# A change to a kernel

A Trainium2 kernel in raw Bass. Each change is traced through the code before it is run; then its result is given, and at the end why.

## The inputs

From the reference program:

~~~python
D_MODEL = 1024
BATCH = 1
SEQ = 256
DEPTH = 2
N_EVEN = (DEPTH + 1) // 2
N_ODD = DEPTH // 2
EPS = 1e-6
GRID_W = 64
MEM_LEN = 256
MEM_HEADS = 4
MEM_HEAD_DIM = 64
MEM_WIDTH = MEM_HEADS * MEM_HEAD_DIM
NA_HEADS = 12
NA_HEAD_DIM = 64
NA_WIDTH = NA_HEADS * NA_HEAD_DIM
NA_WIN_ROWS = 8
NA_WIN_COLS = 16
NA_QBLOCK = 16
NA_BAND = 32
GLA_HEADS = 4
GLA_DK = 96
GLA_DV = 192
GLA_KW = GLA_HEADS * GLA_DK
GLA_VW = GLA_HEADS * GLA_DV
GLA_GATE_RANK = 16
GLA_GATE_NORM = 16.0
GLA_CHUNK = 64
D_FF = 2816
N_EXPERTS = 8
TOP_K = 2
D_FF_EXPERT = 3584
MOE_BLOCK = 256
MIX_WIDTH = NA_WIDTH + MEM_WIDTH
EVEN_IN = 3 * NA_WIDTH + MEM_WIDTH
ODD_IN = 2 * GLA_KW + 2 * GLA_VW + 2 * GLA_GATE_RANK + MEM_WIDTH
kernel_name = "hybrid_natten_gla_moe_encoder"
_drawn_inputs = setup_inputs
def setup_inputs(seed: int = 0) -> dict:
    key = jax.random.key(seed)
    ks = iter(jax.random.split(key, 32))
    D = D_MODEL
    def nrm(shape, scale):
        return scale * jax.random.normal(next(ks), shape, jnp.float32)
    def gain(shape):
        return 1.0 + nrm(shape, 0.02)
    return {
        "x": nrm((BATCH, SEQ, D), 1.0),
        "mem": nrm((BATCH, MEM_LEN, D), 1.0),
        "even_norm1": gain((N_EVEN, D)),
        "even_w_in": nrm((N_EVEN, D, EVEN_IN), D ** -0.5),
        "even_rpb": nrm((N_EVEN, NA_HEADS, 2 * NA_WIN_ROWS - 1, 2 * NA_WIN_COLS - 1), 0.2),
        "even_w_out": nrm((N_EVEN, MIX_WIDTH, D), MIX_WIDTH ** -0.5),
        "even_norm2": gain((N_EVEN, D)),
        "even_w_gate": nrm((N_EVEN, D, D_FF), D ** -0.5),
        "even_w_up": nrm((N_EVEN, D, D_FF), D ** -0.5),
        "even_w_down": nrm((N_EVEN, D_FF, D), D_FF ** -0.5),
        "odd_norm1": gain((N_ODD, D)),
        "odd_w_in": nrm((N_ODD, D, ODD_IN), D ** -0.5),
        "odd_w_gk_fwd": nrm((N_ODD, GLA_GATE_RANK, GLA_KW), GLA_GATE_RANK ** -0.5),
        "odd_b_gk_fwd": nrm((N_ODD, GLA_KW), 0.1),
        "odd_w_gk_bwd": nrm((N_ODD, GLA_GATE_RANK, GLA_KW), GLA_GATE_RANK ** -0.5),
        "odd_b_gk_bwd": nrm((N_ODD, GLA_KW), 0.1),
        "odd_g_norm": gain((N_ODD, GLA_DV)),
        "odd_w_out": nrm((N_ODD, MIX_WIDTH, D), MIX_WIDTH ** -0.5),
        "odd_norm2": gain((N_ODD, D)),
        "odd_w_router": nrm((N_ODD, D, N_EXPERTS), D ** -0.5),
        "odd_w_gate": nrm((N_ODD, N_EXPERTS, D, D_FF_EXPERT), D ** -0.5),
        "odd_w_up": nrm((N_ODD, N_EXPERTS, D, D_FF_EXPERT), D ** -0.5),
        "odd_w_down": nrm((N_ODD, N_EXPERTS, D_FF_EXPERT, D), D_FF_EXPERT ** -0.5),
        "mem_norm": gain((D,)),
        "w_mem_kv": nrm((D, 2 * MEM_WIDTH), D ** -0.5),
        "final_norm": gain((D,)),
    }
def setup_inputs(seed=0):
    import zlib
    import numpy as np
    out = dict(_drawn_inputs(seed))
    spreads = {}
    factors = {'even_norm1': 2.964,
     'odd_b_gk_fwd': 17.678,
     'mem_norm': 8.0,
     'final_norm': 21.973,
     'even_norm2': 5.982,
     'odd_w_gk_fwd': 7.024,
     'odd_w_gk_bwd': 8.0,
     'odd_b_gk_bwd': 8.0,
     'odd_g_norm': 59.508,
     'odd_norm2': 8.0,
     'odd_norm1': 2.762}
    for name, (base, spread) in spreads.items():
        noise = np.random.default_rng([zlib.crc32(name.encode()), seed]).standard_normal(out[name].shape)
        drawn = base * np.exp(spread * noise) if base else spread * noise
        out[name] = __import__('jax').numpy.asarray(drawn.astype(out[name].dtype))
    for name, factor in factors.items():
        out[name] = (out[name] * factor).astype(out[name].dtype)
    return out
~~~

## The kernel

This version passes the check below. Parts that the changes do not touch are left out, as marked.

~~~python
from contextlib import ExitStack
import concourse.bass as bass
from concourse import mybir
ALU = mybir.AluOpType
ACT = mybir.ActivationFunctionType
F32 = mybir.dt.float32
F32R = mybir.dt.float32r
I32 = mybir.dt.int32
U32 = mybir.dt.uint32
AX_X = mybir.AxisListType.X
P = 128
D = 1024
T = 256
TT = T // P
KD = D // P
# ... lines 16 to 25 left out
KW, VW = GH * DK, GH * DV
# ... lines 27 to 34 left out
CUT = 3
# ... lines 36 to 38 left out
FC = 512
# ... lines 40 to 62 left out
BY_TOKEN = [(t, n) for t in range(TT) for n in range(2)]
# ... lines 64 to 74 left out
    (a, i, _), (b, k, _) = found
# ... lines 76 to 124 left out
def build(nc, col, tables, shifts, x, mem, gains, rpb, gate_aug, g_norm, router, mem_kv, even_in, even_out,
          even_gate, even_up, even_down, odd_in, odd_out, exp_gate, exp_up, exp_down, out):
    with ExitStack() as ctx:
        def sb(name, shape, dt=F32):
            return ctx.enter_context(nc.sbuf_tensor(name, shape, dt))
        def sem(name):
            return ctx.enter_context(nc.semaphore(name))
        ps = ctx.enter_context(nc.psum_tensor("ps", [P, 8, 512], F32))
# ... lines 133 to 136 left out
        xn = sb("xn", [P, TT, D])
        xt_both = sb("xt_both", [P, KD, 2 * T], F32R)
        xt_hi, xt_lo = xt_both[:, :, 0:T], xt_both[:, :, T:2 * T]
        hT_hi = sb("hT_hi", [P, 2, 512], F32R)
        hT_lo = sb("hT_lo", [P, 2, 512], F32R)
        gain = sb("gain", [P, D])
# ... lines 143 to 147 left out
        rstd = sb("rstd", [P, 6 * TT])
        gain_of = sb("gain_of", [P, 5 * KD])
# ... lines 150 to 220 left out
        xn_flat = xn[:].rearrange("p t d -> p (t d)")
# ... lines 222 to 227 left out
        pick = take(TT * P).rearrange("p (t s) -> p t s", t=TT)
# ... lines 229 to 234 left out
        gx_hi, gx_lo = xt_hi[:, :, 0:P], xt_lo[:, :, 0:P]
        y_rows = arena[:, r_at + D:r_at + 2 * D]
        row_pick = xt_both[:, 0:TT, P:2 * P]
        y_hi, y_lo = xt_both[:, 2:4, :], xt_both[:, 4:6, :]
# ... lines 239 to 245 left out
                at += HALF * halves
            return pieces
        def cum_ps(d):
            return ps[0:DK, 6 - 2 * d:8 - 2 * d, :].rearrange("p b (n c) -> p (b n) c", c=CH)
        def mixed(pair, p):
            return pair[0][:, p, :] if p < 4 else pair[1][:, (p - 4) // 2, T * (p % 2):T * (p % 2 + 1)]
        def turn_ps(i, b):
# ... lines 253 to 258 stand in the diff
            return ps[:, bank, :].rearrange("p (k t) -> p k t", k=2)[:, :, tokens]
        def out_ps(first_bank, c, t):
            return ps[:, 4 + (first_bank + 2 * c + t) % 4, :]
        top[0] = r_at
        def by_expert():
            return take(TT * E).rearrange("p (t e) -> p t e", t=TT)
        h_turned = arena[:, 0:KD * T].rearrange("p (k t) -> p k t", k=KD)
        r_logit, r_cand, r_rest, r_mask, r_past, r_place = (by_expert() for _ in range(6))
# ... lines 267 to 270 left out
        r_m1, r_m2, r_idx, r_gap, r_gap_exp, r_w1 = (take(TT) for _ in range(6))
# ... lines 272 to 279 left out
        landed = [sem(f"landed_{r}") for r in range(RAW)]
        moe_land = [sem(f"moe_land_{q}") for q in range(MOE_SEMS)]
        hi_ready, lo_ready, slot_done = sem("hi_ready"), sem("lo_ready"), sem("slot_done")
        tables_in, rpb_in, mem_in, x_in, gain_in, gains_in, early_in = (
            sem("tables_in"), sem("rpb_in"), sem("mem_in"), sem("x_in"), sem("gain_in"), sem("gains_in"), sem("early_in"))
        gnorm_in, router_in, gate_w_in, stored = (
            sem("gnorm_in"), sem("router_in"), sem("gate_w_in"), sem("stored"))
        half_ready, zT_ones, at_zeroed = sem("half_ready"), sem("zT_ones"), sem("at_zeroed")
        sumsq_ready, eps_added, rstd_ready, gains_turned, gains_ready = (
            sem("sumsq_ready"), sem("eps_added"), sem("rstd_ready"), sem("gains_turned"), sem("gains_ready"))
        xn_ready = [sem(f"xn_ready_{t}") for t in range(TT)]
        turned, xt_hi_ready, xt_lo_ready = sem("turned"), sem("xt_hi_ready"), sem("xt_lo_ready")
        kv_copied_a, kv_copied_v = sem("kv_copied_a"), sem("kv_copied_v")
        rp_zeroed, rp_parts, bias_mm, bias_ready = sem("rp_zeroed"), sem("rp_parts"), sem("bias_mm"), sem("bias_ready")
        in0_copied_a, in0_copied_v = sem("in0_copied_a"), sem("in0_copied_v")
        scores_done, scores_max, probs_exp, probs_ready, probs_turned, probsT_ready, heads_done = (
            sem("scores_done"), sem("scores_max"), sem("probs_exp"), sem("probs_ready"),
            sem("probs_turned"), sem("probsT_ready"), sem("heads_done"))
        root_spread, root_kept, ff_scaled = sem("root_spread"), sem("root_kept"), sem("ff_scaled")
        mix_hi, mix_lo, out_bank, out_added = sem("mix_hi"), sem("mix_lo"), sem("out_bank"), sem("out_added")
        ff_rest, ff_sum, ff_silu, ff_hid, ff_hi, ff_lo, ff_bank, ff_added = (
            sem("ff_rest"), sem("ff_sum"), sem("ff_silu"), sem("ff_hid"), sem("ff_hi"), sem("ff_lo"), sem("ff_bank"), sem("ff_added"))
        in1_copied_a, in1_copied_v = sem("in1_copied_a"), sem("in1_copied_v")
        root1_spread, root1_kept, rstd2_ready, qm1_ready = (
            sem("root1_spread"), sem("root1_kept"), sem("rstd2_ready"), sem("qm1_ready"))
        gk_zeroed, zT_ready, gate_done, gate_abs, gate_exp, gate_ln, gate_ready = (
            sem("gk_zeroed"), sem("zT_ready"), sem("gate_done"), sem("gate_abs"), sem("gate_exp"),
            sem("gate_ln"), sem("gate_ready"))
        cum_done, blast_ready, decay_ready, exps_done, diff_ready, qk_ready = (
            sem("cum_done"), sem("blast_ready"), sem("decay_ready"),
# ... lines 310 to 315 stand in the diff
        sgn_ready, o_turned = sem("sgn_ready"), sem("o_turned")
        rt_ready, h_turns, h_copied_a, h_copied_v = (
            sem("rt_ready"), sem("h_turns"), sem("h_copied_a"), sem("h_copied_v"))
        dve_own = sem("dve_own")
        logits_done, gap_ready, gap_exp, masks_ready, ranks_done, units_ready = (
            sem("logits_done"), sem("gap_ready"), sem("gap_exp"), sem("masks_ready"),
            sem("ranks_done"), sem("units_ready"))
        silu_ready, hid_ready, hid_turned, hT_hi_ready, hT_lo_ready = (
            sem("silu_ready"), sem("hid_ready"), sem("hid_turned"), sem("hT_hi_ready"), sem("hT_lo_ready"))
        pick_ready, gathered, gx_hi_ready, gx_lo_ready = (
            sem("pick_ready"), sem("gathered"), sem("gx_hi_ready"), sem("gx_lo_ready"))
        slots_cleared, row_ids_in, slots_ready, slots_kept, slots_in = (
            sem("slots_cleared"), sem("row_ids_in"), sem("slots_ready"), sem("slots_kept"), sem("slots_in"))
        y_half, y_ready, slot_known, h_kept, pool_turn2 = (
            sem("y_half"), sem("y_ready"), sem("slot_known"), sem("h_kept"), sem("pool_turn2"))
        pool_turn, rows_kept, rows_known, rows_in = (
            sem("pool_turn"), sem("rows_kept"), sem("rows_known"), sem("rows_in"))
        y_hi_ready, y_lo_ready, y_spread, h_summed = (
            sem("y_hi_ready"), sem("y_lo_ready"), sem("y_spread"), sem("h_summed"))
        h_back = [sem(f"h_back_{t}") for t in range(TT)]
# ... lines 336 to 338 left out
        def _(sp):
            def put(n, src):
                if n >= RAW:
                    sp.wait_ge(lo_ready, n - RAW + 1)
                k, width = src.shape[1], src.shape[2]
                sp.dma_start(raw[:, n % RAW, 0:k * width].rearrange("p (k n) -> p k n", k=k),
                             src).then_inc(landed[n % RAW], 16)
# ... lines 346 to 348 left out
            def next_gain(i):
                sp.dma_start(gain[:], gains[i:i + 1, :].partition_broadcast(P)).then_inc(gain_in, 16)
            sp.dma_start(mem_sb, mem.rearrange("(t p) d -> p t d", p=P)).then_inc(mem_in, 16)
            sp.dma_start(cst[:, 0:EARLY], tables[:, 0:EARLY]).then_inc(early_in, 16)
            sp.dma_start(gain_rows, gains[0:5, :].rearrange("g (k p) -> (g k) p", p=P)).then_inc(gains_in, 16)
            put(0, mem_kv.rearrange(kp, p=P)[:, 0:4, :])
            sp.dma_start(h[:], x.rearrange("(t p) d -> p t d", p=P)).then_inc(x_in, 16)
            put(1, mem_kv.rearrange(kp, p=P)[:, 4:8, :])
            sp.dma_start(shift, shifts).then_inc(rpb_in, 16)
            sp.wait_ge(rp_zeroed, 1)
            for q in range(0, P, 32):
                sp.dma_start(rp_a[q:q + RPB_C], rpb).then_inc(rpb_in, 16)
            halves(S_IN0, even_in, 512 * IN0_BLOCKS[0], 512)
            sp.dma_start(cst[:, EARLY:], tables[:, EARLY:]).then_inc(tables_in, 16)
            sp.dma_start(rt_sb[:], router.rearrange(kp, p=P)).then_inc(router_in, 16)
            at_unused, at_ids = col["unused"][0], col["row_ids"][0]
            sp.dma_start(slots_by_unit, tables[:, at_unused:at_unused + 2 * UCOLS].rearrange("p (u w) -> p u w", w=2)
                         ).then_inc(slots_cleared, 16)
            sp.dma_start(slot_pair[:].rearrange("p j t w -> p (j t w)"), tables[:, at_ids:at_ids + 4 * TT]
                         ).then_inc(row_ids_in, 16)
            sp.dma_start(gnb, g_norm.partition_broadcast(P)).then_inc(gnorm_in, 16)
# ... lines 370 to 374 left out
            for c in range(FF_N + 1):
# ... lines 376 to 379 left out
                    put(ff_slot("down", c - 1), d3[:, 2 * (c - 1):2 * c, :])
                if c == 3:
                    sp.wait_ge(gk_zeroed, 1)
                    for d in range(2):
                        cols = slice(KW * d, KW * (d + 1))
                        sp.dma_start(gk_w[RANK * d:RANK * (d + 1), cols], gate_aug[0:RANK, cols]).then_inc(gate_w_in, 16)
                    sp.dma_start(gk_w[2 * RANK:2 * RANK + 1, :], gate_aug[RANK:RANK + 1, :]).then_inc(gate_w_in, 16)
            for i, (c0, width) in enumerate(IN1_COLS):
# ... lines 388 to 395 stand in the diff
                src = {}
                for c in range(NC):
                    for half in range(2):
                        cols = slice(FC * c, FC * (c + 1))
                        src[moe_slot("gate", c, half)] = wg[:, 4 * half:4 * half + 4, cols]
                        src[moe_slot("up", c, half)] = wu[:, 4 * half:4 * half + 4, cols]
                        src[moe_slot("down", c, half)] = wd[:, 4 * c + 2 * half:4 * c + 2 * half + 2, :]
                for j in range(count):
                    if first_unit and j < MOE_AHEAD + 1:
                        if j == RAW:
                            sp.wait_ge(o_turned, 3)
                        if j < RAW or j == MOE_AHEAD:
                            sp.wait_ge(lo_ready, S_MOE + (j - RAW if j < RAW else j - MOE_AHEAD) + 1)
                    else:
                        sp.wait_ge(lo_ready, base + (S_MOE + j - MOE_AHEAD + 1))
                    pieces = moe_raw(j)
                    k = src[j].shape[1] // len(pieces)
                    for i, (_, dst) in enumerate(pieces):
                        sp.dma_start(dst.rearrange("p (k n) -> p k n", k=k),
                                     src[j][:, k * i:k * (i + 1), :]).then_inc(moe_land[j % MOE_SEMS], 16)
            expert_loads(0, 0, first_unit=True)
            with sp.Fori(1, E) as u:
                expert_loads(u * UNIT_SLOTS, u)
            sp.wait_ge(units_ready, 1)
            n_more = sp.value_load(unit_i[0:1, 0:1], min_val=0, max_val=3)
            for i in range(MAX_UNITS - E):
                with sp.If(n_more > i):
                    e = sp.value_load(unit_i[0:1, 1 + i:2 + i], min_val=0, max_val=E - 1)
                    expert_loads((E + i) * UNIT_SLOTS, e)
            for t in range(TT):
                sp.wait_ge(xn_ready[t], 6)
            next_gain(5)
            sp.wait_ge(h_kept, (n_more + (E - 1)) * 16 + 16 * (TT + 1))
            for t in range(TT):
                sp.dma_start(h[:, t, :], h_rows[P * t:P * (t + 1), :]).then_inc(h_back[t], 16)
            for n in range(2):
                for t in range(TT):
                    cols = slice(512 * n, 512 * (n + 1))
                    sp.wait_ge(xn_ready[t], (8 if t == 0 else 6) + n + 1)
                    sp.dma_start(out[P * t:P * (t + 1), cols], xn[:, t, cols]).then_inc(stored, 16)
            sp.wait_ge(stored, 16 * 2 * TT)
        @block.scalar
        def _(act):
            cut = [0]
            def high_to(last):
                while cut[0] <= last:
# ... lines 442 to 449 left out
                    act.activation(w_hi[:, n % CUT, 0:w], raw[:, n % RAW, 0:w], ACT.Copy).then_inc(hi_ready, 1)
# ... lines 451 to 454 left out
            def mean_squares(i, src, pieces):
                for t, n in pieces:
                    cols = slice(512 * n, 512 * (n + 1))
                    act.activation(xn[:, t, cols], src[:, t, cols], ACT.Square, scale=float(D) ** -0.5,
                                   accum_out=ss[:, TT * i + t, n:n + 1]).then_inc(sumsq_ready, 1)
            def turned_high(i):
                for b in range(4):
                    act.wait_ge(turned, 4 * i + b + 1)
                    for k in (2 * b, 2 * b + 1):
                        ins = act.activation((memT_hi if i == 0 else xt_hi)[:, k, :],
                                             turn_ps(i, b)[:, T * (k % 2):T * (k % 2 + 1)], ACT.Copy,
                                             scale=gain_of[:, KD * i + k:KD * i + k + 1])
                    ins.then_inc(xt_hi_ready, 1)
            def norm(i, src, tokens):
                for t in tokens:
                    k = TT * i + t
                    act.wait_ge(rstd_ready, k + 1)
                    for n in range(2):
                        cols = slice(512 * n, 512 * (n + 1))
                        act.activation(xn[:, t, cols], src[:, t, cols], ACT.Copy,
                                       scale=rstd[:, k:k + 1]).then_inc(xn_ready[t], 1)
            def exps(m):
                for a in range(2):
# ... lines 478 to 481 left out
                    for t in range(TT):
                        src = ps[:, 2 + a, T * t:T * (t + 1)] if PAIRS0[m] >= 6 else s_a[:, a, t, :]
                        act.activation(s_a[:, a, t, :], src, ACT.Exp, bias=stat[:, n, t, 0:1],
                                       accum_out=stat[:, n, t, 1:2]).then_inc(probs_exp, 1)
            def probs_high(m, a):
# ... lines 487 to 490 left out
                act.activation(pT_a[:, a].rearrange("p j q -> p (j q)"), ps[:, 4, :], ACT.Copy).then_inc(probsT_ready, 1)
            def mixed_high(m):
                act.wait_ge(heads_done, 2 * m + 2)
                act.activation(mixed((xt_hi, hT_hi), PAIRS0[m]), ps[:, 5, 0:T], ACT.Copy).then_inc(mix_hi, 1)
# ... lines 495 to 506 left out
            for b in range(2):
                act.activation(mkT[:, b, :], ps[:, 4 + b, 0:T], ACT.Copy).then_inc(kv_copied_a, 1)
            def in0_copy(b):
                act.wait_ge(slot_done, S_IN0 + 2 * b + 2)
                c = IN0_BLOCKS[b]
                src = ps[:, 0, :]
                if c < 3:
                    dst, src = qkT[:, 4 * c:4 * c + 2, :], src.rearrange("p (i t) -> p i t", i=2)
                elif c == 3:
                    dst = v0[:, 0, 0:512]
                else:
                    dst, src = v0[:, :, 512:768], src.rearrange("p (t n) -> p t n", t=TT)
                act.activation(dst, src, ACT.Copy, scale=float(HEAD) ** -0.5 if c < 2 else 1.0).then_inc(in0_copied_a, 1)
# ... lines 520 to 551 left out
            def second_part(dst, bank):
                act.activation(dst.rearrange("p (j t) -> p j t", j=2), ps[:, bank:bank + 2, T:2 * T],
                               ACT.Copy).then_inc(ff_rest, 1)
            for c in range(FF_N):
# ... lines 556 to 561 left out
                if c == 0:
                    act.wait_ge(root_spread, 1)
                    act.activation(root_row, ps[:, 4, 0:T], ACT.Copy).then_inc(root_kept, 1)
# ... lines 565 to 573 left out
                act.activation(hT_hi[:, c % 2, :], hid[:, c % 2, :], ACT.Copy).then_inc(ff_hi, 1)
# ... lines 575 to 586 left out
            act.activation(root1_row, ps[:, 6, 0:T], ACT.Copy).then_inc(root1_kept, 1)
            products(I_Q + 1)
            act.activation(qg[0:DK, 0:2, :], pair_of(qg, 0), ACT.Copy, scale=float(DK) ** -0.5).then_inc(in1_copied_a, 1)
# ... lines 590 to 592 left out
            for i in range(4):
                g = glog[:, i // 2, i % 2, :]
                act.wait_ge(gate_abs, i + 1)
                act.activation(g, g, ACT.Exp, scale=-1.0).then_inc(gate_exp, 1)
# ... lines 597 to 601 left out
            act.activation(kg[0:DK, 0:2, :], pair_of(kg, 2), ACT.Copy).then_inc(in1_copied_a, 1)
# ... lines 603 to 605 left out
            for d in range(2):
                for dst, sign in ((qe, 1.0), (ke, -1.0)):
                    act.activation(dst[0:DK, d].rearrange("p (n c) -> p n c", c=CH), cum_ps(d), ACT.Exp,
                                   scale=sign).then_inc(exps_done, 1)
                act.activation(decay[0:DK, d], blast[0:DK, d], ACT.Exp).then_inc(decay_ready, 1)
            def gates_silu(c):
                products(I_G + 2 * c + 1)
                for t in range(TT):
                    ins = act.activation(sg[:, t, 384 * c:384 * (c + 1)], ps[:, 2 * c + t, 0:384], ACT.Silu,
                                         scale=rstd[:, 3 * TT + t:3 * TT + t + 1])
                ins.then_inc(in1_copied_a, 1)
            gates_silu(0)
            for d in range(2):
                act.wait_ge(kd_turned, 2 * d + 2)
                act.activation(kdt[:, d], ps[:, 4 + 2 * d:6 + 2 * d, 0:KW], ACT.Copy).then_inc(kdt_ready, 1)
# ... lines 621 to 629 left out
            def mem1_probs(p):
                for i in (16 + 2 * p, 17 + 2 * p):
# ... lines 632 to 634 left out
                    act.activation(pT_b[:, i % 2].rearrange("p j q -> p (j q)"), ps[:, 6 + i % 2, :],
                                   ACT.Copy).then_inc(probsT_ready, 1)
            def mem1_high(p):
                act.wait_ge(heads_done, 18 + 2 * p)
                act.activation(hT_hi[:, 0, T * p:T * (p + 1)], ps[:, 3, 0:T], ACT.Copy).then_inc(mix_hi, 1)
# ... lines 640 to 647 left out
            act.activation(v1[:, 0, 0:384], ps[:, 0, 0:384], ACT.Copy, scale=rstd2[:, 0:1]).then_inc(in1_copied_a, 1)
# ... lines 649 to 653 left out
            act.activation(v1[:, 0, 384:768], ps[:, 2, 0:384], ACT.Copy, scale=rstd2[:, 0:1]).then_inc(in1_copied_a, 1)
            mem1_high(1)
            high_to(I_V + 3 + CUT)
            def heads_high(b):
                act.wait_ge(o_turned, b + 1)
                act.activation(xt_hi[:, 2 * b:2 * b + 2, :],
                               ps[:, b, :].rearrange("p (k t) -> p k t", k=2), ACT.Copy).then_inc(mix_hi, 1)
            for i in range(GH):
# ... lines 662 to 664 left out
                for t in range(TT):
# ... lines 666 to 668 left out
                    act.activation(junk[:, k % 2, :], o_ps(i, t), ACT.Square, scale=rstd[:, 3 * TT + t:3 * TT + t + 1],
# ... lines 670 to 672 left out
            def h_copy(turns, dst, src):
                act.wait_ge(h_turns, turns)
                act.activation(dst, src, ACT.Copy).then_inc(h_copied_a, 1)
# ... lines 676 to 679 left out
            h_copy(1, h_turned[:, 0:2, :], turned_ps(0, slice(0, T)))
            high_to(S_OUT1 + 2 + CUT)
            act.wait_ge(out_added, 4 + 3)
            mean_squares(4, h, [(0, 1)])
            for t in range(TT):
                cols = slice(P * t, P * (t + 1))
                h_copy(2 + t, h_turned[:, 4:6, cols], turned_ps(2, cols))
# ... lines 687 to 705 stand in the diff
                    j, n = done[0], S_MOE + done[0]
                    so_far, per_unit = moe_landed(j)
                    act.wait_ge(moe_land[j % MOE_SEMS],
                                u * per_unit + (so_far + (per_unit if j >= UNIT_SLOTS else 0)))
                    act.wait_ge(slot_done, u * UNIT_SLOTS + (n - CUT + 1))
                    for at, src in moe_raw(j):
                        ins = act.activation(w_hi[:, n % CUT, at:at + src.shape[1]], src, ACT.Copy)
# ... lines 713 to 718 left out
            def rest_of_unit(u, last):
                done = [moe_slot("gate", 0, 1) + CUT + 1]
                end = UNIT_SLOTS - 1 if last else UNIT_SLOTS - 1 + CUT
                def hT_high(i):
# ... lines 723 to 725 left out
                    act.activation(hT_hi[:, i % 2, :], ps[:, 4, :], ACT.Copy).then_inc(hT_hi_ready, 1)
# ... lines 727 to 742 left out
                for n in range(2):
# ... lines 744 to 748 left out
                    if last:
                        act.activation(y_hi[:, n, :], ps[:, 5 + n, :], ACT.Copy,
                                       scale=slot_wt[:, 0:1]).then_inc(y_hi_ready, 1)
                    else:
                        act.activation(y_rows[:, 512 * n:512 * (n + 1)], ps[:, 5 + n, :], ACT.Copy,
                                       scale=slot_wt[:, 0:1]).then_inc(y_ready, 1)
# ... lines 755 to 765 left out
            act.wait_ge(xn_ready[0], 8)
            act.wait_ge(rstd_ready, 5 * TT + 1)
            for n in range(2):
                cols = slice(512 * n, 512 * (n + 1))
                act.activation(xn[:, 0, cols], xn[:, 0, cols], ACT.Copy,
                               scale=rstd[:, 5 * TT:5 * TT + 1]).then_inc(xn_ready[0], 1)
        @block.gpsimd
        def _(pool):
# ... lines 774 to 776 left out
            def inverse_root(i):
                for t in range(TT):
                    k = TT * i + t
                    pool.wait_ge(eps_added, k + 1)
                    pool.tensor_tensor(rstd[:, k:k + 1], ss[:, k, 0:1], mhalf[:, 0:1], ALU.pow
                                       ).then_inc(rstd_ready, 1)
# ... lines 783 to 786 left out
            pool.wait_ge(rstd_ready, 6)
# ... lines 788 to 794 left out
            for i in range(GH):
                pool.wait_ge(o_squared, TT * (i + 1))
                k = slice(TT * i, TT * (i + 1))
                pool.tensor_scalar(gss[:, 1, k], gss[:, 0, k], 1.0 / DV, EPS, ALU.mult, ALU.add).then_inc(o_ms, 1)
# ... lines 799 to 804 left out
            for b in range(TT + 1):
                pool.wait_ge(xn_ready[b % TT], 6)
                nc.gpsimd.dma_start(xn_rows[P * b:P * (b + 1), :], xn[:, b % TT, :]).then_inc(rows_kept, 16)
# ... lines 808 to 834 left out
        def _(dve):
# ... lines 836 to 842 left out
            def low_to(last):
                while cut[0] <= last:
# ... lines 845 to 847 left out
                    dve.tensor_tensor(w_lo[:, n % CUT, 0:w], raw[:, n % RAW, 0:w],
                                      w_hi[:, n % CUT, 0:w].bitcast(F32), ALU.subtract).then_inc(lo_ready, 1)
# ... lines 850 to 856 left out
                    dve.wait_ge(sumsq_ready, 4 * i + pieces.index((t, 1)) + 1)
                    dve.tensor_scalar(ss[:, k, 0:1], ss[:, k, 0:1], ss[:, k, 1:2], EPS, ALU.add,
                                      ALU.add).then_inc(eps_added, 1)
            def norm(i, src, tokens):
                for t in tokens:
                    k = TT * i + t
                    dve.wait_ge(rstd_ready, k + 1)
                    for n in range(2):
# ... lines 865 to 878 stand in the diff
                    hi, lo = (memT_hi, memT_lo) if i == 0 else (xt_hi, xt_lo)
                    for k in (2 * b, 2 * b + 1):
                        ins = dve.scalar_tensor_tensor(lo[:, k, :], turn_ps(i, b)[:, T * (k % 2):T * (k % 2 + 1)],
                                                       gain_of[:, KD * i + k:KD * i + k + 1], hi[:, k, :].bitcast(F32),
                                                       ALU.mult, ALU.subtract)
                    ins.then_inc(xt_lo_ready, 1)
            def scores_shifted(m):
                for a in range(2):
# ... lines 887 to 900 left out
            def probs_scaled(m):
                for a in range(2):
# ... lines 903 to 906 left out
                    for t in range(TT):
                        dve.tensor_scalar(s_a[:, a, t, :], s_a[:, a, t, :], stat[:, n, t, 2:3], None,
                                          ALU.mult).then_inc(probs_ready, 1)
            def mixed_low(m):
                dve.wait_ge(mix_hi, m + 1)
                p = PAIRS0[m]
                dve.tensor_tensor(mixed((xt_lo, hT_lo), p), ps[:, 5, 0:T], mixed((xt_hi, hT_hi), p).bitcast(F32),
                                  ALU.subtract).then_inc(mix_lo, 1)
# ... lines 915 to 921 left out
            def h_copy(turns, dst, src):
                dve.wait_ge(h_turns, turns)
                dve.tensor_copy(dst, src).then_inc(h_copied_v, 1)
# ... lines 925 to 934 left out
            dve.tensor_copy(gain_of[:], ps[:, 7, 0:5 * KD]).then_inc(gains_ready, 1)
# ... lines 936 to 950 left out
            for q in (64, 96):
                r0 = DR0 - q // 32 % 2
                dve.wait_ge(rp_parts, q // 32 + 1)
                dve.tensor_tensor(rp_cut[q:q + 32], rp_a[q:q + 32, :, r0:r0 + NDR], rp_cut[q:q + 32].bitcast(F32),
                                  ALU.subtract).then_inc(rp_parts, 1)
# ... lines 956 to 958 left out
            def in0_copy(b):
                dve.wait_ge(slot_done, S_IN0 + 2 * b + 2)
                c = IN0_BLOCKS[b]
                src = ps[:, 1, :].rearrange("p (i t) -> p i t", i=2)
# ... lines 963 to 968 left out
                else:
                    dve.tensor_copy(qkT[:, 4 * c + 2:4 * c + 4, :], src).then_inc(in0_copied_v, 1)
# ... lines 971 to 994 left out
            dve.tensor_tensor(rt_gained[:], rt_sb[:], gain_of[:, 4 * KD:5 * KD].unsqueeze(2).broadcast_to([P, KD, E]),
                              ALU.mult).then_inc(rt_ready, 1)
# ... lines 997 to 1094 left out
            def mem1_norm(p):
                for i in (16 + 2 * p, 17 + 2 * p):
# ... lines 1097 to 1099 left out
                    for t in range(TT):
                        dve.tensor_scalar(s_b[:, i % 3, t, :], s_b[:, i % 3, t, :], stat[:, i, t, 2:3], None,
                                          ALU.mult).then_inc(probs_ready, 1)
            def mem1_low(p):
                dve.wait_ge(mix_hi, 9 + p)
                dve.tensor_tensor(hT_lo[:, 0, T * p:T * (p + 1)], ps[:, 3, 0:T],
                                  hT_hi[:, 0, T * p:T * (p + 1)].bitcast(F32), ALU.subtract).then_inc(mix_lo, 1)
# ... lines 1107 to 1117 left out
            ins.then_inc(sgn_ready, 1)
# ... lines 1119 to 1123 left out
            dve.tensor_scalar(v1[:, 1, 0:384], ps[:, 1, 0:384], rstd2[:, 1:2], None, ALU.mult).then_inc(in1_copied_v, 1)
# ... lines 1125 to 1128 left out
            dve.tensor_scalar(v1[:, 1, 384:768], ps[:, 0, 0:384], rstd2[:, 1:2], None, ALU.mult).then_inc(in1_copied_v, 1)
            mem1_low(1)
            def o_norm(i):
                c = slice(DV * i, DV * (i + 1))
                dve.wait_ge(o_rstd, i + 1)
                for t in range(TT):
                    dve.scalar_tensor_tensor(o1[:, t, c], o_ps(i, t), gss[:, 2, TT * i + t:TT * i + t + 1],
                                             sg[:, t, c], ALU.mult, ALU.mult).then_inc(o_ready, 1)
# ... lines 1137 to 1140 left out
            for i in range(GH):
# ... lines 1142 to 1170 left out
                if i >= 1:
                    dve.wait_ge(sgn_ready, 1)
                    o_norm(i - 1)
            for b in range(3):
# ... lines 1175 to 1177 left out
                dve.tensor_tensor(xt_lo[:, 2 * b:2 * b + 2, :], ps[:, b, :].rearrange("p (k t) -> p k t", k=2),
                                  xt_hi[:, 2 * b:2 * b + 2, :].bitcast(F32), ALU.subtract).then_inc(mix_lo, 1)
# ... lines 1180 to 1196 left out
            def first_of_largest(src, m, cand, idx, onehot):
                mark(dve.tensor_reduce(m, src, AX_X, ALU.max))
                settle()
                mark(dve.tensor_tensor(cand, src, over_e(m), ALU.is_equal))
                settle()
                mark(dve.scalar_tensor_tensor(cand, cand, -100.0, over_t(i8), ALU.mult, ALU.add))
# ... lines 1203 to 1211 left out
            mark(dve.scalar_tensor_tensor(r_rest, r_one1, NEG, r_logit, ALU.mult, ALU.add))
# ... lines 1213 to 1215 left out
            mark(dve.tensor_tensor(r_gap, r_m2, r_m1, ALU.subtract))
            settle()
            dve.wait_ge(rstd_ready, 5 * TT)
            dve.tensor_tensor(r_gap, r_gap, rstd[:, 4 * TT:5 * TT], ALU.mult).then_inc(gap_ready, 1)
# ... lines 1220 to 1225 left out
            dve.tensor_tensor(slot_pair[:, 1, :, 1], r_gap_exp, slot_pair[:, 0, :, 1], ALU.mult).then_inc(slots_ready, 1)
            dve.wait_ge(ranks_done, 1)
            dve.wait_ge(masks_ready, 1)
            mark(dve.scalar_tensor_tensor(r_cand, ps[:, 1, 0:TT * E].rearrange("p (t e) -> p t e", t=TT), 1.0,
                                          r_mask, ALU.add, ALU.mult))
            settle()
            mark(dve.tensor_scalar(u_slot, r_cand, -1.0, None, ALU.add))
            settle()
            for t in range(TT):
                k = 4 * TT + t
                dve.tensor_scalar(pick[:, t, :], iota, u_slot[:, t, 0:1], rstd[:, k:k + 1], ALU.is_equal, ALU.mult
# ... lines 1237 to 1246 stand in the diff
            mark(dve.tensor_tensor_scan(r_number, const("ones")[:, 0:E], r_over, 0.0, ALU.mult, ALU.add))
            settle()
            for j in range(3):
                mark(dve.scalar_tensor_tensor(r_sel[:, j, :], r_number, float(j + 1), r_over,
                                              ALU.is_equal, ALU.mult))
            settle()
            mark(dve.tensor_tensor(r_prod, r_sel, i8.unsqueeze(1).broadcast_to([P, 3, E]), ALU.mult))
            mark(dve.tensor_copy(unit_f[:, 0:1], r_number[:, E - 1:E]))
            settle()
# ... lines 1256 to 1269 stand in the diff
                    dve.wait_ge(hi_ready, u * UNIT_SLOTS + (n + 1))
                    for at, src in moe_raw(done[0]):
                        cols = slice(at, at + src.shape[1])
                        ins = dve.tensor_tensor(w_lo[:, n % CUT, cols], src,
                                                w_hi[:, n % CUT, cols].bitcast(F32), ALU.subtract)
                    ins.then_inc(lo_ready, 1)
                    done[0] += 1
            def hidden_product(u, j0, c):
                dve.wait_ge(slot_done, u * UNIT_SLOTS + (S_MOE + j0 + moe_slot("up", c, 1) + 1))
# ... lines 1279 to 1287 stand in the diff
            settle()
            mark(dve.tensor_scalar(r_shift, r_shift, float(E - 2), float(P), ALU.add, ALU.mult))
            settle()
            mark(dve.tensor_tensor(r_past, r_past, over_t(r_shift), ALU.mult))
            settle()
            mark(dve.tensor_tensor(r_place, r_place, r_past, ALU.add))
            settle()
            mark(dve.tensor_tensor(r_prods, r_one, r_place.unsqueeze(1).broadcast_to([P, 2, TT, E]), ALU.mult))
# ... lines 1296 to 1301 left out
            low_unit(0, begun, up_end)
# ... lines 1303 to 1305 left out
            def rest_of_unit(u, last):
                done = [up_end + 1]
                end = UNIT_SLOTS - 1 if last else UNIT_SLOTS - 1 + CUT
                def hT_low(i):
                    dve.wait_ge(hT_hi_ready, u * NC + (i + 1))
                    dve.tensor_tensor(hT_lo[:, i % 2, :], ps[:, 4, :], hT_hi[:, i % 2, :].bitcast(F32),
                                      ALU.subtract).then_inc(hT_lo_ready, 1)
                for c in range(1, NC):
                    low_unit(u, done, min(moe_slot("gate", c, 1) + CUT, end))
                    hT_low(c - 1)
                    if c < NC - 1:
                        low_unit(u, done, moe_slot("up", c, 1) + CUT)
# ... lines 1318 to 1337 left out
                low_unit(u, done, UNIT_SLOTS - 2)
                hT_low(NC - 1)
                if last:
                    low_unit(u, done, end)
                else:
                    gather_low(u + 1, 0)
                    low_unit(u, done, UNIT_SLOTS - 1)
                    gather_low(u + 1, 1)
                    low_unit(u, done, end)
                    low_unit(u, done, UNIT_SLOTS + up_end)
# ... lines 1348 to 1350 left out
            rest_of_unit(n_more + (E - 1), True)
            for n in range(2):
                dve.wait_ge(y_hi_ready, n + 1)
                dve.scalar_tensor_tensor(y_lo[:, n, :], ps[:, 5 + n, :], slot_wt[:, 0:1], y_hi[:, n, :].bitcast(F32),
                                         ALU.mult, ALU.subtract).then_inc(y_lo_ready, 1)
            for t in range(TT):
                dve.wait_ge(h_back[t], 16)
            for q, (t, n) in enumerate(BY_HALF):
# ... lines 1359 to 1365 stand in the diff
                dve.tensor_tensor(xn[:, 0, cols], h[:, 0, cols], gain[:, cols], ALU.mult).then_inc(xn_ready[0], 1)
            dve.wait_ge(rstd_ready, 5 * TT + 2)
            for n in range(2):
                cols = slice(512 * n, 512 * (n + 1))
                dve.scalar_tensor_tensor(xn[:, 1, cols], h[:, 1, cols], rstd[:, 5 * TT + 1:5 * TT + 2], gain[:, cols],
                                         ALU.mult, ALU.mult).then_inc(xn_ready[1], 1)
        @block.tensor
        def _(pe):
# ... lines 1374 to 1382 left out
            xt = (xt_hi, xt_lo)
            hT = (hT_hi, hT_lo)
            def turn(i):
                norms = i if i < 2 else i - 1
                for t in range(TT):
                    for k in range(KD):
                        if k % 4 == 0:
                            pe.wait_ge(xn_ready[t], 2 * norms + k // 4 + 1)
                        o = T * (k % 2) + P * t
                        ins = pe.transpose(ps[:, k // 2, o:o + P], xn[:, t, P * k:P * (k + 1)], ident)
# ... lines 1393 to 1398 left out
            def project(n0, groups, fresh=None, bank_done=None, halves=range(2), before_last=None, second=(),
                        left=tokens_of, last_in=0):
                for half in halves:
# ... lines 1402 to 1406 left out
                    for g, (dst, form, tok, cols) in enumerate(groups):
# ... lines 1408 to 1477 left out
            pe.transpose(ps[:, 7, 0:5 * KD], gain_rows, ident[0:5 * KD, 0:5 * KD]).then_inc(gains_turned, 1)
# ... lines 1479 to 1811 left out
            def router_products(t, ks, copied):
                pe.wait_ge(h_copied_a, copied)
                pe.wait_ge(h_copied_v, copied)
                for k in ks:
                    ins = pe.matmul(ps[:, t, 0:E], h_turned[:, k, tok[t]], rt_gained[:, k, :],
                                    start=(k == 0), stop=(k == KD - 1))
# ... lines 1818 to 1820 left out
                for t in range(TT):
                    router_products(t, range(0, 4), 1)
                turn_h(0, range(4, 8), 4 + 3).then_inc(h_turns, 1)
            project_out(0, range(2), fresh=[(mix_lo, 12), (mix_lo, 13)], before_last=lambda: turn_heads(2))
            project_out(1, range(1))
            turn_h(0, range(0, 4), 4 + 1)
            turn_h(1, range(0, 4), 4 + 2).then_inc(h_turns, 1)
            project_out(1, range(1, 2), before_last=first_of_router, last_in=1)
# ... lines 1829 to 1848 stand in the diff
            pe.wait_ge(units_ready, 1)
            n_more = pe.value_load(unit_i[0:1, 0:1], min_val=0, max_val=3)
            gx = (gx_hi, gx_lo)
            def unit(u, last):
                def cut_slot(j, k):
                    pe.wait_ge(lo_ready, u * UNIT_SLOTS + (S_MOE + j + 1))
                    return [a[:, (S_MOE + j) % CUT, :].rearrange("p (k n) -> p k n", k=k) for a in (w_hi, w_lo)]
                def hidden(kind, c):
                    for half in range(2):
                        if kind == "gate" and c == 0:
                            pe.wait_ge(gx_lo_ready, u * 2 + (half + 1))
                        w = cut_slot(moe_slot(kind, c, half), 4)
                        for k4 in range(4):
                            k = 4 * half + k4
                            ins = mul3(ps[:, 2 * (c % 2) + (kind == "up"), :], part(gx, k), part(w, k4),
                                       k == 0, k == KD - 1)
# ... lines 1865 to 1887 left out
                def turn_rows(u, b):
# ... lines 1889 to 1892 left out
                    ins.then_inc(gathered, 1)
# ... lines 1894 to 1960 left out
~~~

## The check

Each version is built for the chip and then run in the instruction-level simulator with its race detector on. The run must end, and the outputs must be finite and agree with the reference within bounds. A version can fail by a data race, a semaphore race, a deadlock, NaN or inf, wrong values, a read of memory that it has not written, or a refusal by the build. The simulator fills memory that was never written with NaN and refuses most reads of bytes that still belong to an earlier tile.

## Change 1, to the kernel above

~~~diff
--- before.py
+++ after.py
@@ -253,6 +253,8 @@
             return ps[:, b + 2 if i == 2 else b, :]
         def out0_ps(c, t):
             return ps[:, (0, 1, 6, 7)[2 * c + t], :]
+        def pair_ps(k):
+            return ps[:, (2, 5, 3, 6)[k // 2], P * (k % 2):P * (k % 2 + 1)]
         def o_ps(i, t):
             return ps[:, 6 + i % 2, DV * t:DV * (t + 1)]
         def turned_ps(bank, tokens):
@@ -310,6 +312,7 @@
             sem("exps_done"), sem("diff_ready"), sem("qk_ready"))
         kd_exp, kd_ready, kd_turned, kdt_ready = (
             sem("kd_exp"), sem("kd_ready"), sem("kd_turned"), sem("kdt_ready"))
+        first_gathered, first_hi = sem("first_gathered"), sem("first_hi")
         state_done, states_ready, at_done, at_ready, o_done, o_squared, o_ms, o_rstd, o_ready = (
             sem("state_done"), sem("states_ready"), sem("at_done"), sem("at_ready"), sem("o_done"),
             sem("o_squared"), sem("o_ms"), sem("o_rstd"), sem("o_ready"))
@@ -388,8 +391,6 @@
                 halves(S_IN1 + 2 * i, odd_in, c0, width)
             for c in range(2):
                 halves(S_OUT1 + 2 * c, odd_out, 512 * c, 512)
-            sp.wait_ge(sgn_ready, 1)
-            next_gain(4)
             def expert_loads(base, e, count=UNIT_SLOTS, first_unit=False):
                 wg, wu, wd = (w[bass.ds(e, 1)].rearrange("e (k p) f -> p (e k) f", p=P)
                               for w in (exp_gate, exp_up, exp_down))
@@ -687,19 +688,26 @@
             act.wait_ge(out_added, 4 + 4)
             mean_squares(4, h, [(1, 1)])
             high_to(S_MOE - 1 + CUT)
+            norm(4, h, range(1))
             act.wait_ge(gap_ready, 1)
             act.activation(r_gap_exp, r_gap, ACT.Exp).then_inc(gap_exp, 1)
+            norm(4, h, range(1, TT))
             def gather_high(v, b):
                 act.wait_ge(gathered, v * 2 + (b + 1))
-                act.activation(gx_hi[:, 4 * b:4 * b + 4, :],
-                               ps[:, 2 + b, :].rearrange("p (k t) -> p k t", k=4),
-                               ACT.Copy).then_inc(gx_hi_ready, 1)
-            for b in range(2):
-                act.wait_ge(gathered, b + 1)
                 for k in range(4 * b, 4 * b + 4):
                     ins = act.activation(gx_hi[:, k, :], ps[:, 2 + b, P * (k % 4):P * (k % 4 + 1)], ACT.Copy,
                                          scale=gain_of[:, 4 * KD + k:4 * KD + k + 1])
                 ins.then_inc(gx_hi_ready, 1)
+            def gained_high(k):
+                return act.activation(gx_hi[:, k, :], pair_ps(k), ACT.Copy,
+                                      scale=gain_of[:, 4 * KD + k:4 * KD + k + 1])
+            for b in range(2):
+                act.wait_ge(first_gathered, b + 1)
+                gained_high(4 * b)
+                gained_high(4 * b + 1).then_inc(first_hi, 1)
+                act.wait_ge(gathered, b + 1)
+                gained_high(4 * b + 2)
+                gained_high(4 * b + 3).then_inc(gx_hi_ready, 1)
             act.wait_ge(units_ready, 1)
             def high_unit(u, done, last):
                 while done[0] <= last:
@@ -865,14 +873,6 @@
                         cols = slice(512 * n, 512 * (n + 1))
                         dve.tensor_scalar(xn[:, t, cols], src[:, t, cols], rstd[:, k:k + 1], None, ALU.mult
                                           ).then_inc(xn_ready[t], 1)
-            def norm_gained(i, src):
-                dve.wait_ge(gain_in, 16 * (i - 3))
-                for t, n in BY_TOKEN:
-                    cols = slice(512 * n, 512 * (n + 1))
-                    k = TT * i + t
-                    dve.wait_ge(rstd_ready, k + 1)
-                    dve.scalar_tensor_tensor(xn[:, t, cols], src[:, t, cols], rstd[:, k:k + 1], gain[:, cols],
-                                             ALU.mult, ALU.mult).then_inc(xn_ready[t], 1)
             def turned_low(i):
                 for b in range(4):
                     dve.wait_ge(xt_hi_ready, 4 * i + b + 1)
@@ -1237,10 +1237,11 @@
                                   ).then_inc(pick_ready, 1)
             def gather_low(v, b):
                 dve.wait_ge(gx_hi_ready, v * 2 + (b + 1))
-                dve.tensor_tensor(gx_lo[:, 4 * b:4 * b + 4, :],
-                                  ps[:, 2 + b, :].rearrange("p (k t) -> p k t", k=4),
-                                  gx_hi[:, 4 * b:4 * b + 4, :].bitcast(F32), ALU.subtract
-                                  ).then_inc(gx_lo_ready, 1)
+                for k in range(4 * b, 4 * b + 4):
+                    ins = dve.scalar_tensor_tensor(gx_lo[:, k, :], ps[:, 2 + b, P * (k % 4):P * (k % 4 + 1)],
+                                                   gain_of[:, 4 * KD + k:4 * KD + k + 1], gx_hi[:, k, :].bitcast(F32),
+                                                   ALU.mult, ALU.subtract)
+                ins.then_inc(gx_lo_ready, 1)
             dve.wait_ge(ranks_done, 2)
             mark(dve.tensor_scalar(r_over, ps[:, 0, 0:E], float(P), None, ALU.is_gt))
             settle()
@@ -1256,14 +1257,18 @@
             mark(dve.tensor_reduce(unit_f[:, 1:4], r_prod, AX_X, ALU.add))
             settle()
             dve.tensor_copy(unit_i[:], unit_f).then_inc(units_ready, 1)
+            def gained_low(k):
+                return dve.scalar_tensor_tensor(gx_lo[:, k, :], pair_ps(k),
+                                                gain_of[:, 4 * KD + k:4 * KD + k + 1], gx_hi[:, k, :].bitcast(F32),
+                                                ALU.mult, ALU.subtract)
+            for b in range(2):
+                dve.wait_ge(first_hi, b + 1)
+                gained_low(4 * b)
+                gained_low(4 * b + 1)
+                dve.wait_ge(gx_hi_ready, b + 1)
+                gained_low(4 * b + 2)
+                gained_low(4 * b + 3).then_inc(gx_lo_ready, 1)
             low_to(S_MOE - 1 + CUT)
-            for b in range(2):
-                dve.wait_ge(gx_hi_ready, b + 1)
-                for k in range(4 * b, 4 * b + 4):
-                    ins = dve.scalar_tensor_tensor(gx_lo[:, k, :], ps[:, 2 + b, P * (k % 4):P * (k % 4 + 1)],
-                                                   gain_of[:, 4 * KD + k:4 * KD + k + 1], gx_hi[:, k, :].bitcast(F32),
-                                                   ALU.mult, ALU.subtract)
-                ins.then_inc(gx_lo_ready, 1)
             def low_unit(u, done, last):
                 while done[0] <= last:
                     n = S_MOE + done[0]
@@ -1279,9 +1284,8 @@
                 dve.wait_ge(silu_ready, u * NC + ((NC if j0 else 0) + c + 1))
                 dve.tensor_tensor(hid[:, c % 2, :], silu_sb[:, c % 2, :], ps[:, 2 * (c % 2) + 1, :],
                                   ALU.mult).then_inc(hid_ready, 1)
-            norm_gained(4, h)
             begun = [CUT]
-            low_unit(0, begun, 1 + CUT)
+            low_unit(0, begun, 3 + CUT)
             mark(dve.tensor_tensor(r_shift, r_number, i8, ALU.subtract))
             mark(dve.tensor_scalar(r_past, u_slot, float(P) - 0.5, None, ALU.is_gt))
             mark(dve.scalar_tensor_tensor(r_place, over_t(i8), float(P), u_slot, ALU.mult, ALU.add))
@@ -1359,7 +1363,7 @@
                 dve.wait_ge(y_spread, q + 1)
                 hs = h[:, t, 512 * n:512 * (n + 1)]
                 dve.tensor_tensor(hs, hs, ps[:, q, :], ALU.add).then_inc(h_summed, 1)
-            dve.wait_ge(gain_in, 16 * 2)
+            dve.wait_ge(gain_in, 16)
             for t in range(TT):
                 cols = slice(512 * t, 512 * (t + 1))
                 add_eps(5, BY_HALF, range(t, t + 1))
@@ -1829,20 +1833,24 @@
             router_products(0, range(4, 8), 2)
             turn_h(1, range(4, 8), 4 + 4).then_inc(h_turns, 1)
             router_products(1, range(4, 8), 3).then_inc(logits_done, 1)
-            for _ in range(9):
-                pe.matmul(ps[:, 4, :], xt_hi[:, 0, 0:P], xt_both[:, 0, :], start=True, stop=True)
+            def unread_products(count):
+                for _ in range(count):
+                    pe.matmul(ps[:, 4, :], xt_hi[:, 0, 0:P], xt_both[:, 0, :], start=True, stop=True)
+            unread_products(12)
             pe.wait_ge(masks_ready, 1)
             before, ones = const("before"), const("ones")
             pe.matmul(ps[:, 1, 0:E], before, r_mask[:, 0, :], start=True, stop=True)
             for dst, second in ((ps[:, 1, E:2 * E], before), (ps[:, 0, 0:E], ones)):
                 pe.matmul(dst, ones, r_mask[:, 0, :], start=True, stop=False)
                 pe.matmul(dst, second, r_mask[:, 1, :], start=False, stop=True).then_inc(ranks_done, 1)
+            unread_products(4)
             def gather(b):
                 pe.wait_ge(pick_ready, 2)
                 for k in range(4 * b, 4 * b + 4):
                     for t in range(TT):
-                        ins = pe.matmul(ps[:, 2 + b, P * (k % 4):P * (k % 4 + 1)], h[:, t, P * k:P * (k + 1)],
-                                        pick[:, t, :], start=(t == 0), stop=(t == 1))
+                        ins = pe.matmul(pair_ps(k), h[:, t, P * k:P * (k + 1)], pick[:, t, :], start=(t == 0), stop=(t == 1))
+                    if k % 4 == 1:
+                        ins.then_inc(first_gathered, 1)
                 ins.then_inc(gathered, 1)
             for b in range(2):
                 gather(b)
~~~

### Trace

1. Hunks in order.
- `pair_ps(k)`: k 0,1 in bank 2, k 2,3 in bank 5, k 4,5 in bank 3, k 6,7 in bank 6.
- New semaphores `first_gathered`, `first_hi`.
- SP loses `sp.wait_ge(sgn_ready, 1)` and `next_gain(4)`.
- ACT gains `norm(4, h, ...)` twice (writes `xn`, reads `h`, `rstd[:, 8:10]`, increments `xn_ready`); `gather_high` scales by `gain_of`; the first gather is read in pairs.
- DVE loses `norm_gained`.
- DVE `gather_low` becomes four `scalar_tensor_tensor` per bank.
- DVE first `gx_lo` loop uses `pair_ps` and moves ahead of `low_to(S_MOE - 1 + CUT)`.
- DVE drops the call `norm_gained(4, h)`; `low_unit(0, begun, 3 + CUT)`.
- DVE final wait becomes `gain_in, 16`.
- PE: 12 plus 4 unread matmuls into bank 4; `gather` writes `pair_ps(k)` and increments `first_gathered`.

2. `gain_in`. Before: `next_gain(4)` gave 16, `next_gain(5)` gave 32; the waits were `16 * (4 - 3)` = 16 and 32. Now `next_gain(5)` is the only printed call, so 16 names that one DMA. `next_gain(4)`, which stood behind it, goes too, and `next_gain(5)` stands behind the waits for `xn_ready` 6, so dropping the `sgn_ready` wait frees no overwrite of `gain`. Did that wait also hold back the expert loads behind it? Load j < RAW waits for `lo_ready` at `S_MOE + (j - RAW) + 1`, the low part of one of the last six slots before `S_MOE`, which DVE produces in `low_to` calls before the router code; `j == RAW` waits for `o_turned` 3. The `sgn_ready` increment stands earlier in DVE's in-order queue only if those calls follow line 1117; they are left out.

3. `xn_ready` counts. The removed `norm_gained` gave 2 per token, taking 4 to 6. ACT `norm` gives 2 per token as well: `for n in range(2): ... then_inc(xn_ready[t], 1)`. POOL waits for 6, SP for 6, then 9 and 10 for t = 0 and 7 and 8 for t = 1. The totals are unchanged, and each wait for 6 needs both increments from the single producer.

4. ACT writes `xn` twice now: `mean_squares(4, h, [(1, 1)])` writes `xn[:, 1, 512:1024]` as junk, and `norm` writes it again. Is the second write ordered? `norm` waits `rstd_ready` k + 1 = 9 for t = 0 and 10 for t = 1. POOL increments that after `eps_added`, which DVE increments after `sumsq_ready` at `4 * i + pieces.index((t, 1)) + 1`, an increment attached to the square itself. So both squares of token t have completed. The read of `h` follows `out_added` 7 and 8, already waited on by ACT. Closed by `act.wait_ge(rstd_ready, k + 1)`.

5. Can the new ACT waits form a cycle? DVE waits `rstd_ready, 5 * TT` = 10 before it increments `gap_ready`, so values 9 and 10 depend on nothing ACT does after `mean_squares`. `rstd_ready` 9 precedes `gap_ready` in the chain; `norm` for t = 1 finds 10 already met.

6. Arithmetic. `xn` rows now hold h·rstd without the gain; `gather_high` and `gather_low` both multiply by `gain_of[:, 32 + k]`, inside the 40 columns. With features on partitions this equals the former pre-multiplied value. The first gather uses `pick`, which carries `rstd`, as before. The operands are one PSUM tensor, one SBUF pointer scalar and one SBUF tensor, all from partition 0; the Trainium skill, PSUM — Partial Sum Buffer, allows one PSUM tensor input on VectorE.

7. First gather by hand. b = 0: k 0,1 into bank 2, `first_gathered` 1; k 2,3 into bank 5, `gathered` 1. b = 1: k 4,5 into bank 3, `first_gathered` 2; k 6,7 into bank 6, `gathered` 2. `ins` at `k % 4 == 1` is the t = 1 matmul, and the loop rebinds it before the `gathered` increment. Matmuls complete in program order by the same page. Each group runs start, stop before the next start in its bank, so a later clear touches only bits of a finished group. ACT reads bank 2 while PE writes 5, 3, 6; bank 5 after `gathered` 1; PE does not return to a bank in this loop. DVE reads banks 2 and 3 after `first_hi` 1 and 2, banks 5 and 6 after `gx_hi_ready` 1 and 2, each after ACT's last read of that bank. No two engines meet on a bank here.

8. Earlier users of banks 5 and 6. `out_ps` uses banks 4 to 7, read by DVE's adds counted in `out_added`. `turn_h(1, range(4, 8), 4 + 4)` passes 8, the same count ACT waits on; its body is left out. Independently, PE waits `pick_ready` 2, incremented by DVE after those adds in its in-order queue. ACT's `o_ps` read of bank 6 is covered by the same route through `o_norm`. Bank 4 already took 9 unread matmuls at this place; 12 and 4 more add writes by PE only, and ACT next reads bank 4 after the unit begins.

9. The unread matmuls read `xt_both[:, 0, :]`, which overlaps `gx_hi[:, 0, :]` and `gx_lo[:, 0, :]`. The four new ones precede `gather`; ACT's first write waits `first_gathered` 1, attached to a later matmul, and DVE's follows `first_hi`. Ordered by matmul order.

10. Later users. PE `hidden("gate", 0)` waits `gx_lo_ready` 1, then writes bank 0; `gx_lo_ready` 1 follows all four k on DVE. Half 1 waits for 2, before banks 1, 2, 3 and the y banks `5 + n` are written. DVE's reads of 5 and 6 are finished by then. Later units use `gathered` v·2 + b + 1 with two increments spent, as before.

11. DVE reorder. The `gx_lo` loop now precedes `low_to`. It needs `first_hi`, which needs `gather`, which needs `pick_ready` 2, issued earlier on DVE. ACT's `high_to(S_MOE - 1 + CUT)` stands before the gather reads; do its waits need `lo_ready` from the delayed `low_to`? Those wait lines are left out. In the passing order ACT already finishes that call before `gap_exp`, which DVE consumes before reaching `low_to`, so it cannot need it.

12. `low_unit(0, begun, 6)` covers slots 3 to 6. `hi_ready` for slot 6 needs `slot_done` S_MOE + 4, PE finishing slot 3, which needs `lo_ready` for slot 3 only. If slots 0 to 3 are the gate and up halves of c = 0, `up_end` = 3 + CUT and the later call is empty; `up_end` is left out. `low_unit(0, begun, up_end)` already ran that far before `hidden_product`. The delayed code between yields `slots_ready`, and the printed ACT lines show no wait on it.

13. Weighing. Counts agree, banks are disjoint, no cycle appears in printed lines. The riskiest new access is DVE reading `pair_ps(2)` in bank 5 beside ACT and PE, closed by `dve.wait_ge(gx_hi_ready, b + 1)`; the dropped `sgn_ready` wait is the residual risk. The version should pass.

Verdict before the run: it passes the check (chance of passing: 82 in 100).

### Result

The version passed the check.

## Why change 1 passed

A near version failed with a data race:

~~~text
PsumBankConflict: PSUM bank conflict (core 0): Activation READ(ps) and the earlier PE WRITE(ps) both use PSUM bank 2, partitions 0-31, and nothing orders them: the earlier instruction is PE instruction #2682 and engine Activation is only synchronized with PE instructions through #2678.
Prior Instruction I-7183 :  PE Matmult out=[dt.float32@ps_set+1408:[[4096, 128], [1, 128]]] in=[dt.float32@arena_set+2176:[[13464, 128], [1, 128]], dt.float32@h_set+1408:[[2048, 128], [1, 128]]] start_tensor_calc=False stop_tensor_calc=True tile_size=(128, 128) tile_position=(0, 0)  update:S[gathered]++1
[cut]
~~~

From that version to this one:

~~~diff
--- before.py
+++ after.py
@@ -254,4 +254,6 @@
         def out0_ps(c, t):
             return ps[:, (0, 1, 6, 7)[2 * c + t], :]
+        def pair_ps(k):
+            return ps[:, (2, 5, 3, 6)[k // 2], P * (k % 2):P * (k % 2 + 1)]
         def o_ps(i, t):
             return ps[:, 6 + i % 2, DV * t:DV * (t + 1)]
@@ -698,5 +700,5 @@
                 ins.then_inc(gx_hi_ready, 1)
             def gained_high(k):
-                return act.activation(gx_hi[:, k, :], ps[:, 2 + k // 4, P * (k % 4):P * (k % 4 + 1)], ACT.Copy,
+                return act.activation(gx_hi[:, k, :], pair_ps(k), ACT.Copy,
                                       scale=gain_of[:, 4 * KD + k:4 * KD + k + 1])
             for b in range(2):
@@ -1257,5 +1259,5 @@
             dve.tensor_copy(unit_i[:], unit_f).then_inc(units_ready, 1)
             def gained_low(k):
-                return dve.scalar_tensor_tensor(gx_lo[:, k, :], ps[:, 2 + k // 4, P * (k % 4):P * (k % 4 + 1)],
+                return dve.scalar_tensor_tensor(gx_lo[:, k, :], pair_ps(k),
                                                 gain_of[:, 4 * KD + k:4 * KD + k + 1], gx_hi[:, k, :].bitcast(F32),
                                                 ALU.mult, ALU.subtract)
@@ -1847,6 +1849,5 @@
                 for k in range(4 * b, 4 * b + 4):
                     for t in range(TT):
-                        ins = pe.matmul(ps[:, 2 + b, P * (k % 4):P * (k % 4 + 1)], h[:, t, P * k:P * (k + 1)],
-                                        pick[:, t, :], start=(t == 0), stop=(t == 1))
+                        ins = pe.matmul(pair_ps(k), h[:, t, P * k:P * (k + 1)], pick[:, t, :], start=(t == 0), stop=(t == 1))
                     if k % 4 == 1:
                         ins.then_inc(first_gathered, 1)
~~~

The exposed place is the early ACT read in the first gather. `act.wait_ge(first_gathered, b + 1)` releases `gained_high(4 * b)` and `gained_high(4 * b + 1)` after only half of the block's matmuls, while PE goes on with the next two k.

In the near version all four k of block 0 went to `ps[:, 2 + b, ...]`. ACT read k 0,1 from bank 2 while PE wrote k 2,3 into other columns of it. The message names an Activation read and a PE write on bank 2, the write being I-7183 with `update:S[gathered]++1`, the last matmul of `gather(0)`. ACT was synchronized through #2678 and the write is #2682. That gap of four fits k 2,3 times two tokens. The ACT instruction is not printed and is likely `gained_high(0)` or `gained_high(1)`.

The rule comes from the Trainium skill, PSUM — Partial Sum Buffer: two engines on one bank and quadrant collide even on disjoint columns, so a guard must cover the bank.

`pair_ps` keeps it right with `(2, 5, 3, 6)[k // 2]`. Each pair has its own bank, and each `first_gathered` or `gathered` increment sits on that bank's last gather matmul. The earlier kernel shared bank 2 safely because ACT waited for `gathered` after all four k. A chip run: not run.

The trace in hindsight. Step 7 decided it: it mapped k pairs to banks 2, 5, 3, 6 and placed each increment on a bank's last matmul, which closes the conflict the near version showed. 

Steps 2, 8, 11 and 12 rested partly on left-out lines: the position of the `low_to` calls, the body of `turn_h`, the waits of `high_to`, and `up_end`. Step 12's slot order was a guess, and its claim that the delayed code yields `slots_ready` is not shown: the only printed increment of `slots_ready` stands earlier on DVE, ahead of `dve.wait_ge(ranks_done, 1)`. The pass settles, for the simulator, that dropping the `sgn_ready` wait and moving `low_to` caused no race or deadlock. Step 13 ranked DVE's bank 5 read as riskiest; the near run points to ACT's early bank 2 read.

To carry over. When a change adds an earlier semaphore so that a reader starts on part of a matmul loop's PSUM output, check that no later matmul of that loop writes the same bank and quadrant, even in other columns, with nothing that orders it after the reader.
